# A change to a kernel

A Trainium2 kernel in Tile. Each change is traced through the code before it is run; then its result is given, and at the end why.

## The inputs

From the reference program:

~~~python
D_MODEL = 2048
BATCH = 1
SEQ = 512
DEPTH = 1
DEC_BATCH = 1
DEC_SEQ = 64
PAST_LEN = 512
CHUNK = 64
N_HEADS = 8
HEAD_DIM = 128
ATTN_W = N_HEADS * HEAD_DIM
CONV_GROUPS = 8
CONV_CH = D_MODEL - ATTN_W
CONV_WIDTH = 3
IN_COLS = 3 * ATTN_W + 3 * CONV_CH
D_FF = ((8 * D_MODEL + 3 * 256 - 1) // (3 * 256)) * 256
QBLOCK = 128
EPS = 1e-6
kernel_name = "stick_breaking_shortconv_hybrid_stream_step"
_drawn_inputs = setup_inputs
def setup_inputs(seed: int = 0) -> dict:
    key = jax.random.key(seed)
    ks = jax.random.split(key, 20)
    f32 = jnp.float32
    nrm = lambda k, shape, s: jax.random.normal(k, shape, f32) * s
    return {
        "x_prompt": nrm(ks[0], (BATCH, SEQ, D_MODEL), 1.0),
        "x_sample": nrm(ks[1], (DEC_BATCH, DEC_SEQ, D_MODEL), 1.0),
        "cache_k": nrm(ks[2], (DEPTH, DEC_BATCH, PAST_LEN, N_HEADS, HEAD_DIM), 1.0),
        "cache_v": nrm(ks[3], (DEPTH, DEC_BATCH, PAST_LEN, N_HEADS, HEAD_DIM), 1.0),
        "state_conv": nrm(ks[4], (DEPTH, DEC_BATCH, CONV_WIDTH - 1, CONV_CH), 1.0),
        "g_norm1": 1.0 + nrm(ks[5], (DEPTH, D_MODEL), 0.01),
        "w_in": nrm(ks[6], (DEPTH, D_MODEL, IN_COLS), D_MODEL ** -0.5),
        "g_q": 1.0 + nrm(ks[7], (DEPTH, HEAD_DIM), 0.01),
        "g_k": 1.0 + nrm(ks[8], (DEPTH, HEAD_DIM), 0.01),
        "conv_w": nrm(ks[9], (DEPTH, CONV_WIDTH, CONV_CH), CONV_WIDTH ** -0.5),
        "g_attn_out": 1.0 + nrm(ks[10], (DEPTH, ATTN_W), 0.01),
        "g_conv_out": 1.0 + nrm(ks[11], (DEPTH, CONV_CH), 0.01),
        "w_out": nrm(ks[12], (DEPTH, D_MODEL, D_MODEL), D_MODEL ** -0.5),
        "g_norm2": 1.0 + nrm(ks[13], (DEPTH, D_MODEL), 0.01),
        "w_gate": nrm(ks[14], (DEPTH, D_MODEL, D_FF), D_MODEL ** -0.5),
        "w_up": nrm(ks[15], (DEPTH, D_MODEL, D_FF), D_MODEL ** -0.5),
        "w_down": nrm(ks[16], (DEPTH, D_FF, D_MODEL), D_FF ** -0.5),
    }
def setup_inputs(seed=0):
    import zlib
    import numpy as np
    out = dict(_drawn_inputs(seed))
    spreads = {}
    factors = {'g_norm1': 3.739,
     'g_q': 8.0,
     'g_k': 5.404,
     'g_attn_out': 47.129,
     'g_conv_out': 43.536,
     'g_norm2': 31.593,
     'state_conv': 3.977}
    for name, (base, spread) in spreads.items():
        noise = np.random.default_rng([zlib.crc32(name.encode()), seed]).standard_normal(out[name].shape)
        drawn = base * np.exp(spread * noise) if base else spread * noise
        out[name] = __import__('jax').numpy.asarray(drawn.astype(out[name].dtype))
    for name, factor in factors.items():
        out[name] = (out[name] * factor).astype(out[name].dtype)
    return out
~~~

## The kernel

This version passes the check below. Parts that the changes do not touch are left out, as marked.

~~~python
import heapq
import math
from contextlib import ExitStack
import concourse.bass as bass
import concourse.tile as tile
from concourse import mybir
from concourse.masks import make_identity
from concourse._compat import with_exitstack
F32 = mybir.dt.float32
F32R = mybir.dt.float32r
AF = mybir.ActivationFunctionType
ALU = mybir.AluOpType
PSUM = bass.MemoryType.PSUM
P = 128
TP = 512
TS = 64
T = TP + TS
HALF = T // 2
HALVES = ((0, HALF), (HALF, T))
D = 2048
KD = D // P
NH = 8
AW = NH * P
# ... lines 24 to 28 left out
EPS = 1e-6
NEG = -1.0e30
QB = TP // P
NP = KD // 2
NFP = NFF // 2
DC = D // 256
SLOTS = 7
FORMS = 7
DOWN = (
    (0, 0, 3), (1, 0, 4), (2, 0, 5), (3, 0, 6), (4, 0, 5), (5, 0, 5), (6, 0, 7), (7, 0, 4), (0, 3, 7), (1, 4, 7),
    (7, 4, 8), (2, 5, 9), (4, 5, 10), (5, 5, 10), (0, 7, 12), (3, 6, 12), (1, 7, 12), (6, 7, 13), (7, 8, 14),
    (4, 10, 15), (2, 9, 15), (5, 10, 16), (0, 12, 17), (1, 12, 17), (3, 12, 17), (6, 13, 17), (7, 14, 17),
    (2, 15, 18), (4, 15, 18), (0, 17, 22), (1, 17, 22), (3, 17, 22), (6, 17, 22), (7, 17, 22), (5, 16, 22),
    (2, 18, 22), (4, 18, 22),
# ... lines 43 to 50 stand in the diff
    done, calls, gone = [0] * DC, [], 0
    for d, a, b in DOWN:
        assert done[d] == a and b <= gone + SLOTS
        done[d] = b
        calls.append([p + SLOTS for p in range(gone, min(done)) if p + SLOTS < NFP])
        gone = min(done)
    assert gone == NFP
    return calls
class Pipeline:
    def __init__(self):
        self.now, self.seq, self.heap = 0, 0, []
    def spawn(self, gen, delay=0):
        self.seq += 1
        heapq.heappush(self.heap, (self.now + delay, self.seq, gen))
    def run_due(self):
        while self.heap and self.heap[0][0] <= self.now:
            gen = heapq.heappop(self.heap)[2]
            try:
                self.spawn(gen, next(gen))
# ... lines 70 to 85 left out
):
    nc = tc.nc
    mm = nc.tensor.matmul
    xp, xs = x_prompt[0], x_sample[0]
    ck, cv = cache_k[0, 0], cache_v[0, 0]
    w_in, w_out, w_gate, w_up, w_down = w_in[0], w_out[0], w_gate[0], w_up[0], w_down[0]
    yp, ys = y_prompt[0], y_sample[0]
    kp, vp, ks, vs = k_prompt[0, 0], v_prompt[0, 0], k_sample[0, 0], v_sample[0, 0]
    ctx.enter_context(tc.manual_schedule(engines={mybir.EngineType.PE}))
    nc.scalar.preload_act_table_set("natural_log_exp_and_others")
    const = ctx.enter_context(tc.tile_pool(name="const", bufs=1, side="left"))
    wpool = ctx.enter_context(tc.tile_pool(name="wpool", bufs=2, side="left"))
    rpool = ctx.enter_context(tc.tile_pool(name="rpool", bufs=1, side="left"))
    tmp = tc.alloc_tile_pool(name="tmpa", bufs=2, side="left")
    rpad = ctx.enter_context(tc.tile_pool(name="rpad", bufs=1, side="right"))
    rpad.tile([P, 56], F32, name="rpad_t")
    ypool = tc.alloc_tile_pool(name="ypool", bufs=1, reuse_waits="tile", side="right")
    tpool = tc.alloc_tile_pool(name="tpool", bufs=1, reuse_waits="tile", side="right")
    xpool = tc.alloc_tile_pool(name="xpool", bufs=1, side="right")
    lpool = tc.alloc_tile_pool(name="lpool", bufs=1, reuse_waits="tile", side="left")
# ... lines 106 to 109 left out
    v_dram = tc.dram_tile([NH, P, 5, P], F32, name="v_dram")
    mixc_dram = tc.dram_tile([NG, P, 2, T], F32, name="mixc_dram")
    ps_pj = ctx.enter_context(tc.tile_pool(name="ps_pj", bufs=3, space=PSUM))
    ps_z = tc.alloc_tile_pool(name="ps_z", bufs=1, space=PSUM)
    def misc(name):
        return ps_z.tile([P, 512], F32, tag="misc", name=name, bufs=2)
# ... lines 116 to 123 left out
    UNITS = {n - NA: (kind, i, 0, NP) for n, (kind, i) in enumerate(HEADS_A)}
# ... lines 125 to 132 left out
    raw_tile = {"A": wpool.tile([P, 2, 2048], F32, tag="raw", name="raw_a", bufs=1)}
    def weight_raw(i):
        src, nk, ncol = specs[i]
        raw = raw_tile["A"][:, i % 2, : nk * ncol]
        return raw, raw.rearrange("p (k c) -> p k c", k=nk), src
    def weight_split(i):
        nk, ncol = specs[i][1:]
        hi = wpool.tile([P, 2048], F32R, tag="whi", name=f"whi{i}")[:, : nk * ncol]
        lo = wpool.tile([P, 2048], F32R, tag="wlo", name=f"wlo{i}")[:, : nk * ncol]
# ... lines 142 to 144 left out
        nc.scalar.copy(out=hi[:, a:b], in_=raw[:, a:b])
# ... lines 146 to 151 left out
    def split_weight(lo_eng):
        raw = raws[len(ready)]
        n = specs[len(ready)][1] * specs[len(ready)][2]
        hi, lo = weight_split(len(ready))
# ... lines 156 to 171 left out
    pipe = Pipeline()
# ... lines 173 to 178 left out
    def split(hi, lo, src, lo_eng=None):
        nc.scalar.copy(out=hi, in_=src)
        (lo_eng or nc.vector).tensor_tensor(out=lo, in0=src, in1=hi.bitcast(F32), op=ALU.subtract)
    def parts(name, bufs=2):
        t = tmp.tile([P, 2, HALF], F32R, tag="hl", name=name, bufs=bufs)
        return t[:, 0], t[:, 1]
    ident = const.tile([P, P], F32, name="ident")
    make_identity(nc, ident)
    oner = const.tile([P, P], F32R, name="oner")
# ... lines 188 to 211 left out
    def rsqrt_mean(dst, src, n, width):
        ms = tmp.tile([P, HALF], F32, tag="ms", name="ms", bufs=1)[:, :width]
        y = tmp.tile([P, HALF], F32, tag="acc", name="y", bufs=1)[:, :width]
        t = tmp.tile([P, HALF], F32, tag="t", name="t", bufs=1)[:, :width]
        nc.vector.tensor_scalar(out=ms, in0=src, scalar1=1.0 / n, scalar2=EPS, op0=ALU.mult, op1=ALU.add)
        nc.scalar.activation(out=y, in_=ms, func=AF.Ln)
        nc.scalar.activation(out=y, in_=y, func=AF.Exp, scale=-0.5)
        nc.vector.tensor_tensor(out=t, in0=y, in1=y, op=ALU.mult)
        nc.vector.scalar_tensor_tensor(out=t, in0=t, scalar=-0.5, in1=ms, op0=ALU.mult, op1=ALU.mult)
        nc.vector.scalar_tensor_tensor(out=dst, in0=t, scalar=1.5, in1=y, op0=ALU.add, op1=ALU.mult)
    def channel_sums(src_hi, src_lo, a, b, name):
        ps = misc(name)[:, : b - a]
        mm(ps, oner, src_hi, start=True, stop=False)
        mm(ps, oner, src_lo, start=False, stop=True)
        return ps
# ... lines 227 to 238 left out
    def source(n, c):
        kind, i, a, m = UNITS[n]
        if n >= 0:
            w = {"gate": w_gate, "up": w_up, "down": w_down}[kind]
            c0 = 2 * i * P + (c or 0) * P
        else:
            w, c0 = w_in, {"qk": c * AW + i * P, "v": 2 * AW + (2 * i + c) * P, "gb": 3 * AW + (2 * i + c) * P,
# ... lines 246 to 248 left out
    def load_columns(gone=(), one=False):
        free.extend(gone)
        while wanted and room(*wanted[0]) and (one or not hold):
            n, c = wanted.pop(0)
            one = False
            src, wide_, m = source(n, c)
            halves = room(n, c)
            for h in halves:
                free.remove(h)
            t = raw_tile[halves[0][0]]
            t = t[:, halves[0][1], :] if len(halves) == 1 else t.rearrange("p h e -> p (h e)")
            t = t[:, : 2 * m * wide_]
            nc.sync.dma_start(out=t.rearrange("p (k e) -> p k e", e=wide_), in_=src)
            if c is None:
                v = t.rearrange("p (j s h c) -> p j s h c", s=2, h=2, c=P)
                region[n, 0], region[n, 1] = (v[:, :, :, 0, :], halves), (v[:, :, :, 1, :], ())
            else:
                region[n, c] = t.rearrange("p (j s c) -> p j s c", s=2, c=P), halves
# ... lines 267 to 271 left out
        st, m, tt = unit[n], UNITS[n][3], nc.vector.tensor_tensor
# ... lines 273 to 283 left out
    def prepare(n, p_):
        st = unit.setdefault(n, {"summed": -1, "split": set()})
        m = UNITS[n][3]
        if p_ == 1:
            st["a11"], st["a12"] = (region[n, 0][0][:, :, q, :] for q in range(2))
        if p_ == 6:
            while st["summed"] not in (6, 3):
                one_sum(n)
        if p_ == 3:
            while st["summed"] != 3:
                one_sum(n)
        src = {1: "a11", 2: "a12", 3: "a12", 4: "a22", 5: "s1", 6: "a11", 7: "a21"}[p_]
        slot_turn[0] += 1
        whl = wpool.tile([P, 2, NP, P], F32R, tag=("whi", "wlo")[slot_turn[0] % 2], name="whl")[:, :, :m]
        split(whl[:, 0], whl[:, 1], st[src])
        operand[n, p_] = whl
        st["split"].add(p_)
        if n >= NGU:
            if p_ == 1:
                summing.append(n)
            if summing and p_ != 2:
                k = summing[0]
                if unit[k]["summed"] != 6 or p_ == 6:
                    one_sum(k)
                if unit[k]["summed"] == 3:
                    summing.pop(0)
            if p_ in (3, 4):
                st["gone"] = st.get("gone", 0) + 1
                if st["gone"] == 2:
                    load_columns(region.pop((n, 0))[1])
            return
        for c, need in enumerate(({1, 2, 6, 3}, {5, 7, 4})):
            if p_ in need and need <= st["split"]:
                load_columns(region.pop((n, c))[1])
    def one_sum(n):
        st = unit[n]
# ... lines 320 to 329 left out
    def frames(n, p_):
        kind, _, a, m = UNITS[n]
# ... lines 332 to 340 left out
    def run(n, p_, early=False):
        st = unit[n]
# ... lines 343 to 354 left out
        def add(c, i, ps, part=None):
# ... lines 356 to 375 left out
            x = ps_z.tile([P, 512], F32, tag="z0", name="psx2")[:, :HALF]
# ... lines 377 to 391 left out
        elif p_ == 5:
            multiply(st["y"], n, 5, False)
            st["u4"] = kept("acc")
            if early:
                done(0, 1, st["v"], st["u4"])
            if "w" in st:
                add(1, 1, None if later else st["w"], st["u4"])
                done(1, 1, st["w"], st["u4"])
        elif p_ == 3 and early:
            st["v"] = ps_pj.tile([P, HALF], F32, tag="pj", name="psv")
            multiply(st["v"], n, 3, True)
        elif p_ == 3:
            multiply(st["y"], n, 3, False)
            add(0, 1, st["y"])
            done(0, 1, st["y"])
        else:
            multiply(st["w"], n, 4, False)
            add(1, 0, st["w"], None if later else st["u2"])
            done(1, 0, st["w"], st["u2"])
            del unit[n]
    b11 = xpool.tile([P, NP, 2, HALF], F32R, name="b11")
    bod = xpool.tile([P, NP, 2, 2, HALF], F32R, name="bod")
    b12a = lpool.tile([P, NP - 1, 2, HALF], F32R, tag="rb", name="b12a")
# ... lines 415 to 421 stand in the diff
            t = b11[:, j]
        elif p_ in (2, 3):
            t = bod[:, j, p_ - 2]
        elif p_ in (5, 6):
            t = t12a[j][:, p_ - 5]
        else:
            t = t34a[j][:, {7: 0, 4: 1}[p_]]
        return t[:, 0, :], t[:, 1, :]
    R1 = None
    XCH = ((0, 1), (1, 2)) + tuple((k, k + 2) for k in range(2, KD, 2))
    xin, xsn = {}, {}
    def load_x(c):
        k0, k1 = XCH[c]
        j, o = k0 // 2, k0 % 2 * 4 * P
        if o == 0:
            xin[f"t{j}"] = tpool.tile([P, 8 * P], F32, tag=f"t{j}", name=f"xin{j}")
        xin[c] = xin[f"t{j}"][:, o : o + 4 * (k1 - k0) * P].rearrange("p (i c) -> p i c", i=4)
        nc.sync.dma_start(out=xin[c], in_=xp[:, k0 * P : k1 * P].rearrange("(i p) c -> p i c", p=P))
    def load_s(c):
        t = tmp.tile([P, 2, HALF], F32, tag="hl", name="xsn", bufs=3).rearrange("p i t -> p (i t)")
        xsn[c] = t[:TS, : 4 * P]
        nc.sync.dma_start(out=xsn[c], in_=xs[:, 4 * c * P : 4 * (c + 1) * P])
    stp = {}
    banks = {}
    def turn_x(kt):
# ... lines 447 to 458 left out
        if q == 0:
            stp[j] = ypool.tile([P, 2, T], F32, tag=f"y{j}", name=f"st{j}")
        st = stp[j]
        nc.scalar.copy(out=st[:, q, :TP], in_=psx)
# ... lines 463 to 466 left out
        if q == 0:
            for (a, b), d in zip(HALVES, (b11[:, j], b12a[:, j] if j < NP - 1 else b12b)):
                nc.scalar.activation(out=d[:, 0, :], in_=st[:, 0, a:b], func=AF.Copy, scale=g)
                nc.vector.scalar_tensor_tensor(out=d[:, 1, :], in0=st[:, 0, a:b], scalar=g, in1=d[:, 0, :].bitcast(F32),
                                               op0=ALU.mult, op1=ALU.subtract)
        else:
            s2 = st[:, 1, :].rearrange("p (i t) -> p i t", i=2)
            nc.vector.tensor_scalar(out=bod[:, j, :, 0, :], in0=s2, scalar1=g, scalar2=None, op0=ALU.mult)
            nc.vector.scalar_tensor_tensor(out=bod[:, j, :, 1, :], in0=s2, scalar=g, in1=bod[:, j, :, 0, :].bitcast(F32),
                                           op0=ALU.mult, op1=ALU.subtract)
    def x_sums(j, tag):
        st = stp[j]
        ev, od = st[:, 0], st[:, 1]
        ge, go = g1c[:, 2 * j : 2 * j + 1], g1c[:, 2 * j + 1 : 2 * j + 2]
        b11s = tmp.tile([P, HALF], F32, tag="ms", name="b11s", bufs=1)
        b22s = tmp.tile([P, HALF], F32, tag="t", name="b22s", bufs=1)
        nc.scalar.activation(out=b11s, in_=ev[:, :HALF], func=AF.Copy, scale=ge)
        nc.scalar.activation(out=b22s, in_=od[:, HALF:], func=AF.Copy, scale=go)
        ta, tb = (tmp.tile([P, 2, HALF], F32, tag=tag, name="tab", bufs=3 if tag == "hl" else 2) for _ in range(2))
        t1, t2, t3, t4 = ta[:, 0], ta[:, 1], tb[:, 0], tb[:, 1]
        nc.vector.scalar_tensor_tensor(out=t1, in0=ev[:, HALF:], scalar=ge, in1=b11s, op0=ALU.mult, op1=ALU.subtract)
        nc.gpsimd.tensor_tensor(out=t2, in0=b22s, in1=t1, op=ALU.subtract)
        nc.vector.scalar_tensor_tensor(out=t3, in0=ev[:, HALF:], scalar=ge, in1=b22s, op0=ALU.mult, op1=ALU.subtract)
        nc.vector.scalar_tensor_tensor(out=t4, in0=od[:, :HALF], scalar=go, in1=t2, op0=ALU.mult, op1=ALU.subtract)
        two = t12a[j] = tpool.tile([P, 2, 2, HALF], F32R, tag=f"t{j}", name=f"t12a_{j}")
# ... lines 492 to 543 stand in the diff
                        t = bod[:, kt // 2, i]
# ... lines 545 to 553 stand in the diff
                    psg = misc("ps_g1")
                    nc.tensor.transpose(psg[:, :KD], g1raw, ident[:KD, :KD])
# ... lines 556 to 616 stand in the diff
        for i in range(4):
            nc.tensor.transpose(pa[:, i * P : (i + 1) * P], E[:, i * P : (i + 1) * P], ident)
        ta = hl_tile("tok")[:, :TP]
        nc.scalar.copy(out=ta, in_=pa)
        ta = ta.rearrange("p (i d) -> p i d", d=P)
        nc.sync.dma_start(out=dst.rearrange("(i p) d -> p i d", p=P), in_=ta)
        if dram is not None:
            nc.sync.dma_start(out=dram[:, :4, :], in_=ta)
        yield 3
        pb = misc("tok_b")
        nc.tensor.transpose(pb[:, :P], E[:, T - P : T], ident)
        tb = hl_tile("tokz")[:, :P]
        nc.scalar.copy(out=tb, in_=pb[:, :P])
# ... lines 630 to 637 stand in the diff
    cstate = rpool.tile([P, 2, 2, NG], F32, name="cstate")
# ... lines 639 to 645 stand in the diff
        nc.scalar.activation(out=ms, in_=ss, func=AF.Identity, scale=1.0 / P, bias=epsc)
        nc.scalar.activation(out=y, in_=ms, func=AF.Ln)
        nc.scalar.activation(out=y, in_=y, func=AF.Exp, scale=-0.5)
        nc.scalar.activation(out=t, in_=y, func=AF.Square)
        nc.vector.scalar_tensor_tensor(out=t, in0=t, scalar=-0.5, in1=ms, op0=ALU.mult, op1=ALU.mult)
        nc.vector.scalar_tensor_tensor(out=t, in0=t, scalar=1.5, in1=y, op0=ALU.add, op1=ALU.mult)
        nc.vector.scalar_tensor_tensor(out=E[:, a:b], in0=E[:, a:b], scalar=col("gk") if c else gqs, in1=t,
                                       op0=ALU.mult, op1=ALU.mult)
        seen[n, c] = seen.get((n, c), 0) + 1
# ... lines 655 to 665 stand in the diff
            a_done(n, c, i, ps, part)
    def a_done(n, c, i, ps, part):
        kind, g = UNITS[n][:2]
        a, b = HALVES[i]
        if kind in ("v", "qk"):
            if (n, c) not in etile:
                etile[n, c] = e_tile(f"E{n}")
            E = etile[n, c]
            bank = ps
            if part is not None:
                nc.vector.tensor_tensor(out=E[:, a:b], in0=ps, in1=part, op=ALU.add)
                ps = E[:, a:b]
            nc.vector.tensor_tensor(out=E[:, a:b], in0=ps, in1=R1[:, a:b], op=ALU.mult)
            if kind == "qk":
                sq = hl_tile("sq")[:, :HALF] if c == i == 1 else bank
                s2 = tmp.tile([P, 2, HALF], F32R, tag="hl", name="s2", bufs=3)
                nc.scalar.activation(out=sq, in_=E[:, a:b], func=AF.Square)
                nc.scalar.copy(out=s2[:, 0], in_=sq)
                nc.vector.tensor_tensor(out=s2[:, 1], in0=sq, in1=s2[:, 0].bitcast(F32), op=ALU.subtract)
                pipe.spawn(normed(n, g, c, a, b, s2, E))
                return
            seen[n, c] = seen.get((n, c), 0) + 1
            if seen[n, c] == 2:
                h = 2 * g + c
                pipe.spawn(tokens(E, vp[:, h, :], vs[:, h, :], v_dram[h], 3 if n == -1 else 7))
            return
        if kind == "gh":
            if g not in ctile:
                ctile[g] = lpool.tile([P, UW - 2], F32, tag=f"c{g % 2}", name="c")
            cg = ctile[g]
# ... lines 696 to 705 stand in the diff
                nc.gpsimd.memset(utile[g][:, 0:2], 0.0)
                for r in range(2):
                    nc.gpsimd.tensor_copy(utile[g][:, TP + 2 + r : TP + 3 + r], col("st", r * NG + g))
            u = utile[g]
            if part is not None:
                t = hl_tile("ghs")[:, : b - a]
                nc.vector.tensor_tensor(out=t, in0=ps, in1=part, op=ALU.add)
            else:
                t = ps
            for p0, p1, o in pieces(a, b):
                nc.vector.tensor_tensor(out=u[:, p0 + 2 + o : p1 + 2 + o], in0=t[:, p0 - a : p1 - a],
                                        in1=cg[:, p0:p1], op=ALU.mult)
            seen[n] = seen.get(n, 0) + 1
            if seen[n] == 2:
                nc.gpsimd.tensor_copy(cstate[:, 0, :, g], u[:, TP : TP + 2])
                nc.gpsimd.tensor_copy(cstate[:, 1, :, g], u[:, UW - 2 : UW])
                nc.scalar.activation(out=cg, in_=u[:, 0 : UW - 2], func=AF.Copy, scale=col("cw", g))
                for r in (1, 2):
                    nc.vector.scalar_tensor_tensor(out=cg, in0=u[:, r : UW - 2 + r], scalar=col("cw", r * NG + g),
                                                   in1=cg, op0=ALU.mult, op1=ALU.add)
                for p0, p1, o in pieces(0, T):
                    nc.gpsimd.tensor_tensor(out=cg[:, p0 + o : p1 + o], in0=cg[:, p0 + o : p1 + o], in1=R1[:, p0:p1],
                                            op=ALU.mult)
            return
        g = 2 * g + c
        os_ = hl_tile("oc")
        o_, sq = os_[:, :HALF], os_[:, HALF:]
        m = tmp.tile([P, 2, HALF], F32R, tag="hl", name="mc", bufs=3)
        src = ps
        if part is not None:
            nc.vector.tensor_tensor(out=o_, in0=ps, in1=part, op=ALU.add)
            src = o_
        for p0, p1, o in pieces(a, b):
            nc.vector.tensor_tensor(out=o_[:, p0 - a : p1 - a], in0=src[:, p0 - a : p1 - a],
                                    in1=ctile[g][:, p0 + o : p1 + o], op=ALU.mult)
        if not accc:
            accc.append(rpool.tile([P, T], F32, tag="R", name="accc", bufs=2))
        if ("acc", i) not in seen:
            seen["acc", i] = 1
            nc.scalar.activation(out=accc[0][:, a:b], in_=o_, func=AF.Square)
        else:
            nc.scalar.activation(out=sq, in_=o_, func=AF.Square)
            nc.gpsimd.tensor_tensor(out=accc[0][:, a:b], in0=accc[0][:, a:b], in1=sq, op=ALU.add)
        nc.scalar.activation(out=m[:, 0], in_=o_, func=AF.Copy, scale=col("gc", g))
# ... lines 750 to 766 stand in the diff
    for n in range(2 - NA, -3):
        order += [(n + 1, 1), (n, 3), (n, 4), (n + 1, 2), (n + 1, 6), (n + 1, 7), (n + 1, 5)]
    order += [(-2, 1), (-3, 3), (-3, 4), (-2, 2), (-2, 6), (-2, 5), (-2, 3), (-1, 1), (-1, 2), (-1, 3),
              (-2, 7), (-2, 4), (-1, 6), (-1, 5), (-1, 7), (-1, 4)]
    early = {-NA, 1 - NA, -1}
    mixc = []
    for k_ in range(2, 4):
        prepare(*order[k_])
    for k_, (n, p_) in enumerate(order):
        run(n, p_, n in early)
        if k_ + 4 < len(order):
            prepare(*order[k_ + 4])
            if order[k_ + 4] in ((-2, 3), (-1, 6)):
                load_weight()
        if (n, p_) == (-1, 3):
            xpool.release()
            cpool = tc.alloc_tile_pool(name="cpool", bufs=1, reuse_waits="tile", side="right")
            mixc = cpool.tile([P, NG, 2, T], F32R, name="mixc")
# ... lines 785 to 788 left out
    free.clear()
    lpool.release()
    bpool = tc.alloc_tile_pool(name="bpool", bufs=1, reuse_waits="tile", side="left")
# ... lines 792 to 794 left out
    ws = bpool.tile([P, 384], F32, name="ws")
    kcT = bpool.tile([P, TP], F32, name="kcT")
    neg1r, trir = (bpool.tile([P, P], F32R, name=name) for name in ("neg1r", "trir"))
    m01, mneg = (bpool.tile([P, P], F32, name=name) for name in ("m01", "mneg"))
    s01, sneg = (bpool.tile([P, TS], F32, name=name) for name in ("s01", "sneg"))
    cV = bpool.tile([P, 4, P], F32, name="cV")
    vtok = bpool.tile([P, 5, P], F32, name="vtok")
    sph, spl = (bpool.tile([P, T], F32R, name=name) for name in ("sph", "spl"))
# ... lines 803 to 828 left out
    for j in range(NP):
        x2t.append(ypool.tile([P, 2, T], F32, tag=f"y{j}", name=f"x2_{j}"))
# ... lines 831 to 837 left out
    def out_proj(frame, R, after=None):
        for c in range(D // 256):
            whi, wlo = next_weight()
# ... lines 841 to 843 left out
                    ps = ps_pj.tile([P, HALF], F32, tag="pj", name="pjo")
# ... lines 845 to 849 left out
    Rc = rpool.tile([P, T], F32, tag="R", name="Rc", bufs=2)
    def group_scale(acc_, R, bufs):
        p_ = []
        for a, b in HALVES:
            s2 = tmp.tile([P, 2, HALF], F32R, tag="hl", name="s2g", bufs=bufs)
# ... lines 855 to 857 left out
        for s2, (a, b) in zip(p_, HALVES):
            ss = channel_sums(s2[:, 0], s2[:, 1], a, b, "ssg")
# ... lines 860 to 865 left out
        nc.scalar.copy(out=cst, in_=pst[:32, :P])
# ... lines 867 to 873 left out
    kw = dict(start=False, skip_group_check=True)
    bt = {}
    def open_b():
        bt["accA"] = rpool.tile([P, T], F32, tag="R", name="accA", bufs=2)
        hl = [tmp.tile([P, 2, HALF], dt, tag="hl", name="hbl", bufs=3).rearrange("p i t -> p (i t)") for dt in (F32, F32, F32R)]
# ... lines 879 to 891 left out
    def keys_cached():
        kc = misc("kc")
        for i in range(4):
            nc.tensor.transpose(kc[:, i * P : (i + 1) * P], cK[:, i, :], ident)
        nc.scalar.copy(out=kcT, in_=kc)
    width = (512, 384, 256)
    full = (512, 384, 384)
    def attend(h):
# ... lines 900 to 902 left out
        def scores(i):
            kk, q0 = slice(i * P, (i + 1) * P), i * P
            if i == 3:
                mm(zb[i], kf[:, kk], qf[:, q0:TP], stop=False, **kw)
                return
            for n, (a_, b_) in enumerate(((kh, qh), (kl, qh), (kh, ql))):
                mm(zb[i], a_[:, kk], b_[:, q0:TP], start=(n == 0), stop=False, skip_group_check=True)
        for b in (2, 1, 0):
            z[b] = ps_z.tile([P, 512], F32, tag=f"z{b}", name=f"z{b}")
# ... lines 912 to 919 left out
            for i in blocks:
                nc.gpsimd.tensor_tensor(out=pb[i][:, :P], in0=pb[i][:, :P], in1=m01, op=ALU.mult)
            split(ph[b], pl[b], pr[b][:, : width[b]])
            if b == 2:
                nc.gpsimd.tensor_tensor(out=pb[2][:, P:], in0=pb[2][:, P:], in1=pb[3], op=ALU.add)
                split(s1h, s1l, pb[2])
            if b == 1:
# ... lines 927 to 932 stand in the diff
            mm(zs[:, b * TS : b * TS + P], lk, qf[:, T - P : T], start=True, stop=True, skip_group_check=True)
        nc.scalar.copy(out=ws[:, TS:], in_=zs[:, TS : TS + 320])
        if h + 1 < NH:
            load_qk(h + 1)
        softplus(sp[:, :320], ws[:, TS:], sp[:, :320])
        nc.gpsimd.tensor_tensor(out=sp[:, 256:320], in0=sp[:, 256:320], in1=s01, op=ALU.mult)
        sums = sp[:, 320:]
        nc.gpsimd.tensor_copy(sums[:, 192:256], sp[:, 256:320])
        for b in (2, 1, 0):
            nc.gpsimd.tensor_tensor(out=sums[:, b * TS : (b + 1) * TS], in0=sums[:, (b + 1) * TS : (b + 2) * TS],
                                    in1=sp[:, (b + 1) * TS : (b + 2) * TS], op=ALU.add)
        split(sph, spl, sp)
# ... lines 945 to 968 stand in the diff
        mm(zb[2], trir, pl[2], stop=True, **kw)
        weights(2)
        yield 4
        mm(zb[1], trir, ph[1], stop=False, **kw)
        mm(zb[1], trir, pl[1], stop=False, **kw)
# ... lines 974 to 989 stand in the diff
        def mixed(ps, a, b):
# ... lines 991 to 1010 stand in the diff
            else:
# ... lines 1012 to 1022 stand in the diff
            pipe.spawn(attend(h))
            yield PERIOD
    pipe.spawn(group_scale(accc[0], Rc, 3))
    pipe.spawn(state_out())
    pipe.spawn(heads())
    out_proj(lambda k: (mixc[:, k, 0, :], mixc[:, k, 1, :]), Rc)
    pipe.flush()
# ... lines 1030 to 1032 left out
    tmp.release()
    tmp = tc.alloc_tile_pool(name="tmp", bufs=2, reuse_waits="tile", side="left")
    lpad = tc.alloc_tile_pool(name="lpad", bufs=1, side="left")
    lpad.tile([P, 64], F32, name="lpad_t")
    Ra = rpool.tile([P, T], F32, tag="R", name="Ra", bufs=2)
    pipe.spawn(group_scale(accA, Ra, 2))
# ... lines 1039 to 1041 left out
    h2z = h2pool.tile([P, 3 * KD - 3 * SB, HALF], F32R, tag="z", name="h2_z")
# ... lines 1043 to 1054 left out
    def after_b2(kt):
        for i, (a, b) in enumerate(HALVES):
            hi, lo = h2(kt, i)
            src = x2(kt)[:, a:b]
# ... lines 1059 to 1063 left out
            else:
                sq = tmp.tile([P, HALF], F32, tag="sq", name="sq2")
# ... lines 1066 to 1072 left out
    R2 = rpool.tile([P, T], F32, tag="R", name="R2", bufs=2)
    parts2 = []
    for i in range(2):
        sh, sl = parts("sq2")
        split(sh, sl, acc2[i])
        parts2.append((sh, sl))
    def row_scale2():
        for i, (a, b) in enumerate(HALVES):
            ss = channel_sums(*parts2[i], a, b, "ss2")
            rsqrt_mean(R2[:, a:b], ss, D, HALF)
    tpool.release()
    tpool = tc.alloc_tile_pool(name="tpool", bufs=1, reuse_waits="tile", side="right")
# ... lines 1085 to 1091 left out
    def ps_tile(name):
        turn[0] += 1
        if turn[0] % 2:
            return ps_pj.tile([P, HALF], F32, tag="pj", name=name)
        return ps_z.tile([P, 512], F32, tag=f"z{turn[0] // 2 % 3}", name=name)[:, :HALF]
    def frame_sums():
        for j in range(NP):
# ... lines 1099 to 1113 left out
            t34.append(ypool.tile([P, 2, 2, HALF], F32R, tag=f"y{j}", name=f"t34_{j}"))
# ... lines 1115 to 1123 left out
            t = tmp.tile([P, 2, HALF], F32R, tag="hl", name="form")
# ... lines 1125 to 1152 left out
            s = tmp.tile([P, HALF], F32, tag="sq", name="ut") if c == i else h2pool.tile([P, HALF], F32, tag="hx", name="ux", bufs=2)
# ... lines 1154 to 1164 left out
    def wide(kind, hold=None):
        pss = {}
        for kk in range(2):
            whi, wlo = next_weight()
# ... lines 1169 to 1189 left out
    w2pool = tc.alloc_tile_pool(name="w2pool", bufs=1, reuse_waits="tile", side="left")
    spool[0] = w2pool
    raw_tile["B"] = w2pool.tile([P, 2, 2048], F32, name="raw_b")
    load_columns([("B", 0), ("B", 1)])
    slots = {}
# ... lines 1195 to 1213 left out
    acc = {}
# ... lines 1215 to 1239 left out
        spare.append(lambda name=name, q=q: spare_tile(name, q))
# ... lines 1241 to 1256 left out
        slots[p] = [t[:, 2 * f : 2 * f + 2, :] for f in range(FORMS)]
        nc.sync.dma_start(out=t.bitcast(F32), in_=hid_dram[p].rearrange("f p t -> p f t"))
    def store_y(n, c, i):
        d = UNITS[n][1]
        src, cs, f0 = acc[d, c, i], slice((2 * d + c) * P, (2 * d + c + 1) * P), HALVES[i][0]
# ... lines 1262 to 1268 left out
        def work():
            yield 9
            po = misc("pot")[:, : 3 * P]
            for q in range(3):
                w = min(P, HALF - q * P)
                nc.tensor.transpose(po[:w, q * P : (q + 1) * P], src[:, q * P : q * P + w], ident)
            yield 3
            ob = src[:, : 2 * P].rearrange("p (i c) -> p i c", c=P)
            nc.scalar.copy(out=ob, in_=po[:, : 2 * P].rearrange("p (i c) -> p i c", c=P))
            obs = down["pool"].tile([r, P], F32, tag="obs", name="obs", bufs=2)
            nc.scalar.copy(out=obs, in_=po[:r, 2 * P :])
            yield 4
            if i == 0:
                nc.sync.dma_start(out=yp[: 2 * P, cs].rearrange("(i p) c -> p i c", p=P), in_=ob)
            else:
                put(f0, ob[:, 0, :])
                put(f0 + P, ob[:, 1, :])
            put(f0 + 2 * P, obs)
# ... lines 1287 to 1295 left out
    for k_, (n, p_) in enumerate(order):
# ... lines 1297 to 1339 left out
def kernel(**inputs):
# ... lines 1341 to 1347 left out
    for name in _INS:
        a = _np.ascontiguousarray(inputs[name])
        arrays[f"in_{name}_dram"] = a
        args.append(nc.dram_tensor(f"in_{name}_dram", a.shape, _mybir.dt.from_np(a.dtype), kind="ExternalInput").ap())
    for i, (shape, dtype) in enumerate(_OUTS):
        dt = _mybir.dt.from_np(_np.dtype(dtype))
        args.append(nc.dram_tensor(f"out_{i}_dram", shape, dt, kind="ExternalOutput").ap())
# ... lines 1355 to 1358 left out
~~~

## The check

Each version is built for the chip and then run in the instruction-level simulator with its race detector on. The run must end, and the outputs must be finite and agree with the reference within bounds. A version can fail by a data race, a semaphore race, a deadlock, NaN or inf, wrong values, a read of memory that it has not written, or a refusal by the build. The simulator fills memory that was never written with NaN and refuses most reads of bytes that still belong to an earlier tile. Tile gives a tile its slot at its first write; tiles of one tag take their slots in the order in which the code first writes them, while other ready work may be reordered; a deadlock over slots is found when the kernel is built. The race detector takes semaphore waits and drains, with what follows from them, as order. Queue order serves between TensorE's matmuls and transposes, except in the row-tile case below; on another engine it does not order a compute instruction's write after an earlier compute instruction's read, whatever the distance. It also counts as data races, when nothing orders them, two engines on one PSUM bank and 32-partition quadrant, reads included; two matmuls from different row tiles of one tiling mode into one bank and quadrant; and two Pool instructions in which different Q7 cores both read or both write the same 16 partitions, the cores being counted from each operand's start partition. A wait on an engine's compute instruction covers its earlier compute instructions. Most reads of SBUF or PSUM bytes last written under another tensor's name are refused, padding included.

## Change 1, to the kernel above

~~~diff
--- before.py
+++ after.py
@@ -43,8 +43,8 @@
 )
 HEADS_A = (
     ("gh", 0), ("gh", 1), ("qk", 0), ("gb", 0), ("qk", 1), ("gh", 2), ("qk", 2), ("gh", 3), ("qk", 3), ("gb", 1),
-    ("v", 1), ("gh", 4), ("qk", 4), ("gh", 5), ("qk", 5), ("gb", 2), ("v", 2), ("gh", 6), ("qk", 6), ("gh", 7),
-    ("gb", 3), ("qk", 7), ("v", 3),
+    ("gh", 4), ("qk", 4), ("gh", 5), ("qk", 5), ("gb", 2), ("v", 2), ("gh", 6), ("qk", 6), ("gh", 7), ("gb", 3),
+    ("qk", 7), ("v", 3),
 )
 NA = len(HEADS_A)
 def down_calls():
@@ -415,7 +415,8 @@
     b12b = lpool.tile([P, 2, HALF], F32R, tag="s1", name="b12b")
     vecs = lpool.tile([P, T + 4], F32, tag="u", name="vecs")
     vraw, g1raw = vecs[:, :P], vecs[:KD, P : 2 * P]
-    accx = rpool.tile([P, T], F32, tag="R", name="accx", bufs=2)
+    ssx = vecs[:, 2 * P : 2 * P + 45].rearrange("p (i c) -> p i c", i=5)
+    ssr, rst, nhalf = (vecs[:, o : o + 5] for o in (304, 312, 320))
     t12a, t34a = {}, {}
     def a_frame(p_, j):
         if p_ == 1:
@@ -492,52 +493,60 @@
         split(two[:, :, 0, :], two[:, :, 1, :], ta)
         t34a[j] = ypool.tile([P, 2, 2, HALF], F32R, tag=f"y{j}", name=f"t34a_{j}")
         split(t34a[j][:, :, 0, :], t34a[j][:, :, 1, :], tb)
-    def x_square(kt, eng):
-        st = stp[kt // 2][:, kt % 2, :]
-        sq = accx if kt == 0 else lpool.tile([P, T + 2], F32, tag="c1", name="sqx")[:, :T]
-        if eng is nc.scalar:
-            eng.activation(out=sq, in_=st, func=AF.Square)
+    def square(src, acc, eng):
+        if eng is nc.vector:
+            eng.scalar_tensor_tensor(out=src, in0=src, scalar=1.0, in1=src, op0=ALU.mult, op1=ALU.mult, accum_out=acc)
         else:
-            eng.tensor_tensor(out=sq, in0=st, in1=st, op=ALU.mult)
-        if kt:
-            nc.gpsimd.tensor_tensor(out=accx, in0=accx, in1=sq, op=ALU.add)
+            eng.activation(out=src, in_=src, func=AF.Square, accum_out=acc)
+    def x_squares(j):
+        for c in ((0, 1) if j == 0 else (j + 1,)):
+            for i in range(4):
+                square(xin[c][:, i, :], ssx[:, i, c : c + 1], nc.vector if i == 3 else nc.scalar)
     def store_x(j):
         nc.sync.dma_start(out=xt_dram[2 * j : 2 * j + 2].rearrange("k p t -> p k t"), in_=stp[j])
+    def e_tile(name):
+        return tmp.tile([P, 2, HALF], F32, tag="e", name=name).rearrange("p i t -> p (i t)")
+    def hl_tile(name):
+        return tmp.tile([P, 2, HALF], F32, tag="hl", name=name, bufs=3).rearrange("p i t -> p (i t)")
     LAG = 3
-    w0 = []
     with tc.manual_schedule(engines={mybir.EngineType.Activation, mybir.EngineType.DVE, mybir.EngineType.SP}):
-        for q in range(2):
-            w0.append((wpool.tile([P, 2048], F32R, tag="whi", name="whi"), wpool.tile([P, 2048], F32R, tag="wlo", name="wlo")))
+        wv = {}
         def raw0(q):
-            return raw_tile["A"][:, 1 - q // 2, q % 2 * 1024 : (q % 2 + 1) * 1024]
-        def load_w0(q):
+            return raw_tile["A"][:, q // 2, q % 2 * 1024 : (q % 2 + 1) * 1024]
+        def load_wv(v, q):
+            c0 = 2 * AW + 2 * v * P
             nc.sync.dma_start(out=raw0(q).rearrange("p (k c) -> p k c", k=4),
-                              in_=w_in[4 * q * P : 4 * (q + 1) * P, 2 * AW : 2 * AW + 2 * P].rearrange("(k p) c -> p k c", p=P))
-        def split_w0(q):
-            hi, lo = (t[:, q % 2 * 1024 : (q % 2 + 1) * 1024] for t in w0[q // 2])
+                              in_=w_in[4 * q * P : 4 * (q + 1) * P, c0 : c0 + 2 * P].rearrange("(k p) c -> p k c", p=P))
+        def split_wv(v, q):
+            if q % 2 == 0:
+                wv[v, q // 2] = [wpool.tile([P, 2048], F32R, tag=tag, name=tag) for tag in ("whi", "wlo")]
+            hi, lo = (t[:, q % 2 * 1024 : (q % 2 + 1) * 1024] for t in wv[v, q // 2])
             split(hi, lo, raw0(q))
         load_x(0)
         load_s(0)
         nc.sync.dma_start(out=g1raw, in_=g_norm1[0].rearrange("(r c) -> r c", c=P))
         load_x(1)
-        load_w0(0)
+        load_wv(0, 0)
         load_x(2)
         load_s(1)
         load_x(3)
-        load_w0(1)
+        load_wv(0, 1)
         load_x(4)
         load_s(2)
         load_x(5)
-        load_w0(2)
+        load_wv(0, 2)
         load_x(6)
         load_x(7)
-        load_w0(3)
+        load_wv(0, 3)
         load_x(8)
         load_s(3)
         nc.vector.memset(vraw, 0.0)
+        nc.vector.memset(vecs[:, 2 * P :], 0.0)
+        nc.vector.memset(ssx[TS:, 4, :], 1.0)
+        nc.vector.memset(nhalf, -0.5)
         v0ps = [[ps_pj.tile([P, HALF], F32, tag="pj", name="pj") if (c, i) != (1, 1) else
                  ps_z.tile([P, 512], F32, tag="z2", name="pjz")[:, :HALF] for i in range(2)] for c in range(2)]
-        def step0(kt):
+        def step0(v, banks_, kt):
             for c in range(2):
                 for i in range(2):
                     if kt % 2:
@@ -545,9 +554,12 @@
                     else:
                         t = b11[:, kt // 2] if i == 0 else b12a[:, kt // 2] if kt < KD - 2 else b12b
                     for n, (w_, x_) in enumerate(((0, 0), (1, 0), (0, 1))):
-                        w3 = w0[kt // 8][w_].rearrange("p (k c) -> p k c", k=8)
-                        mm(v0ps[c][i], w3[:, kt % 8, c * P : (c + 1) * P], t[:, x_, :], start=(kt == 0 and n == 0),
+                        w3 = wv[v, kt // 8][w_].rearrange("p (k c) -> p k c", k=8)
+                        mm(banks_[c][i], w3[:, kt % 8, c * P : (c + 1) * P], t[:, x_, :], start=(kt == 0 and n == 0),
                            stop=(kt == KD - 1 and n == 2))
+        def x_task(j):
+            x_squares(j)
+            x_sums(j, "e" if j < 2 else "hl")
         for kt in range(KD + LAG):
             if kt < KD:
                 if kt == 0:
@@ -556,61 +568,66 @@
                     nc.vector.tensor_copy(out=g1c, in_=psg[:, :KD])
                 turn_x(kt)
             if kt in (0, 4, 8, 12):
-                split_w0(kt // 4)
-            if kt == 6:
+                split_wv(0, kt // 4)
+            if kt in (2, 6, 10, 14):
+                square(xsn[kt // 4], ssx[:TS, 4, kt // 4 : kt // 4 + 1], nc.scalar)
+            if kt == 5:
+                load_wv(1, 0)
+                load_wv(1, 1)
                 load_vectors()
+            if kt == 13:
+                load_wv(1, 2)
+                load_wv(1, 3)
+            if kt % 2 == 0 and kt >= 2:
+                if kt <= KD:
+                    store_x(kt // 2 - 1)
+            if kt in (13, 15):
+                split_wv(1, (kt - 13) // 2)
+            if kt in (7, 11, 17):
+                x_task((kt - 7) // 4)
+            if kt >= LAG:
+                step0(0, v0ps, kt - LAG)
+        e0 = [e_tile(f"E0{c}") for c in range(2)]
+        for c in range(2):
+            for i, (a, b) in enumerate(HALVES):
+                if i:
+                    nc.scalar.copy(out=e0[c][:, a:b], in_=v0ps[c][i])
+                else:
+                    nc.vector.tensor_copy(out=e0[c][:, a:b], in_=v0ps[c][i])
+        v1ps = [[ps_z.tile([P, 512], F32, tag=f"z{i}", name="pjz")[:, :HALF] for i in range(2)],
+                [ps_pj.tile([P, HALF], F32, tag="pj", name="pj") for i in range(2)]]
+        load_columns([("A", 0)])
+        for kt in range(KD):
+            if kt in (1, 4):
+                split_wv(1, 2 + kt // 4)
+            if kt in (0, 3, 6, 9, 12):
+                x_task(3 + kt // 3)
+            if kt == 5:
                 load_columns([("A", 1)])
+            if kt == 10:
+                prepare(-NA, 1)
             if kt == 14:
-                for j in range(4):
-                    store_x(j)
-                load_columns([("A", 0)])
-            if kt == KD:
-                for j in range(4, 8):
-                    store_x(j)
-            if kt in (6, 9, 12, 15, 18):
-                x_sums((kt - 6) // 3, "e" if kt < 12 else "hl")
-            if kt < 8:
-                x_square(kt, nc.gpsimd)
-            if kt == 17:
-                prepare(-NA, 1)
-            if kt == 18:
                 prepare(-NA, 2)
-            if kt >= LAG:
-                step0(kt - LAG)
+            step0(1, v1ps, kt)
+            if kt == KD - 2:
+                nc.vector.reduce_sum(out=ssr, in_=ssx, axis=mybir.AxisListType.X)
+                nc.vector.tensor_scalar(out=ssr, in0=ssr, scalar1=1.0 / D, scalar2=EPS, op0=ALU.mult, op1=ALU.add)
+                nc.gpsimd.tensor_tensor(out=rst, in0=ssr, in1=nhalf, op=ALU.pow)
+                dg = [hl_tile("dg") for _ in range(2)]
+                dg = [dg[0][:, i * P : (i + 1) * P] for i in range(4)] + [dg[1][:, :TS]]
+                for i in range(5):
+                    n = P if i < 4 else TS
+                    nc.vector.tensor_scalar(out=dg[i][:n], in0=ident[:n, :n], scalar1=rst[:n, i : i + 1], scalar2=None,
+                                            op0=ALU.mult)
         turn_vectors()
-    def x_rest():
-        for j in range(5, NP):
-            x_sums(j, "hl")
-            yield 5
-        for kt in range(8, KD):
-            x_square(kt, nc.scalar)
-            yield 1
-        p_ = []
-        for a, b in HALVES:
-            sh, sl = parts("sqx", 3)
-            split(sh, sl, accx[:, a:b])
-            p_.append((sh, sl))
-        yield 14
-        for (sh, sl), (a, b) in zip(p_, HALVES):
-            ss = channel_sums(sh, sl, a, b, "ssx")
-            rsqrt_mean(R1[:, a:b], ss, D, HALF)
-        for work in waiting:
-            work()
-        waiting.clear()
-        ready1.append(True)
-        yield 2
-        for E in e0:
-            nc.vector.tensor_tensor(out=E, in0=E, in1=R1, op=ALU.mult)
-        for c in range(2):
-            pipe.spawn(tokens(e0[c], vp[:, c, :], vs[:, c, :], v_dram[c], 6 + 12 * c))
-    waiting, ready1 = [], []
-    def scaled(work):
-        if ready1:
-            work()
-        else:
-            waiting.append(work)
-    def e_tile(name):
-        return tmp.tile([P, 2, HALF], F32, tag="e", name=name).rearrange("p i t -> p (i t)")
+        R1 = rpool.tile([P, T], F32, tag="R", name="R1", bufs=2)
+        psr, psr2 = misc("ps_r1"), misc("ps_r1s")
+        for i in range(5):
+            n = P if i < 4 else TS
+            dst = psr[:, i * P : (i + 1) * P] if i < 4 else psr2[:, :TS]
+            mm(dst, oner.bitcast(F32)[:n, :], dg[i][:n], start=True, stop=True)
+        nc.vector.tensor_copy(R1[:, :TP], psr)
+        nc.vector.tensor_copy(R1[:, TP:], psr2[:, :TS])
     def tokens(E, dst, dst_s, dram, lag):
         yield lag
         pa = misc("tok_a")
@@ -630,8 +647,6 @@
         nc.sync.dma_start(out=dst_s, in_=tb[TS:, :])
         if dram is not None:
             nc.sync.dma_start(out=dram[:, 4, :], in_=tb)
-    def hl_tile(name):
-        return tmp.tile([P, 2, HALF], F32, tag="hl", name=name, bufs=3).rearrange("p i t -> p (i t)")
     UW = T + 4
     ctile, utile, etile, seen = {}, {}, {}, {}
     accc = []
@@ -639,7 +654,7 @@
     def pieces(a, b):
         return ((a, min(b, TP), 0),) + (((TP, b, 2),) if b > TP else ())
     def normed(n, h, c, a, b, s2, E):
-        yield 13
+        yield 17
         ms = ss = channel_sums(s2[:, 0], s2[:, 1], a, b, "ss")
         yt = hl_tile("yt")
         y, t = yt[:, :HALF], yt[:, HALF:]
@@ -655,11 +670,11 @@
         if seen[n, c] == 2:
             nc.sync.dma_start(out=qk_dram[h, c], in_=E)
             if c:
-                pipe.spawn(tokens(E, kp[:, h, :], ks[:, h, :], None, 10))
+                pipe.spawn(tokens(E, kp[:, h, :], ks[:, h, :], None, 8 if n == -2 else 20))
     def a_finish(n, c, i, ps, part):
         if UNITS[n][0] == "gb" and c == i == 0:
             def later():
-                yield 6
+                yield 12
                 a_done(n, c, i, ps, part)
             pipe.spawn(later())
         else:
@@ -696,10 +711,8 @@
             seen[n, i] = seen.get((n, i), 0) + 1
             if seen[n, i] == 1:
                 nc.vector.tensor_tensor(out=cg[:, a:b], in0=ps, in1=part, op=ALU.add)
-                def twice():
-                    nc.vector.tensor_tensor(out=cg[:, a:b], in0=cg[:, a:b], in1=R1[:, a:b], op=ALU.mult)
-                    nc.gpsimd.tensor_tensor(out=cg[:, a:b], in0=cg[:, a:b], in1=R1[:, a:b], op=ALU.mult)
-                scaled(twice)
+                nc.vector.tensor_tensor(out=cg[:, a:b], in0=cg[:, a:b], in1=R1[:, a:b], op=ALU.mult)
+                nc.gpsimd.tensor_tensor(out=cg[:, a:b], in0=cg[:, a:b], in1=R1[:, a:b], op=ALU.mult)
                 return
             if g not in utile:
                 utile[g] = lpool.tile([P, UW], F32, tag="u", name="u")
@@ -750,17 +763,16 @@
         nc.vector.scalar_tensor_tensor(out=m[:, 1], in0=o_, scalar=col("gc", g), in1=m[:, 0].bitcast(F32),
                                        op0=ALU.mult, op1=ALU.subtract)
         nc.sync.dma_start(out=mixc_dram[g][:, :, a:b], in_=m.bitcast(F32))
-    e0 = [e_tile(f"E0{c}") for c in range(2)]
+    e1 = [lpool.tile([P, UW - 2], F32, tag=f"c{c}", name="E1")[:, :T] for c in range(2)]
     for c in range(2):
         for i, (a, b) in enumerate(HALVES):
-            if i:
-                nc.scalar.copy(out=e0[c][:, a:b], in_=v0ps[c][i])
-            else:
-                nc.vector.tensor_copy(out=e0[c][:, a:b], in_=v0ps[c][i])
+            nc.vector.tensor_tensor(out=e1[c][:, a:b], in0=v1ps[c][i], in1=R1[:, a:b], op=ALU.mult)
+        pipe.spawn(tokens(e1[c], vp[:, 2 + c, :], vs[:, 2 + c, :], v_dram[2 + c], 4 + 5 * c))
     raw_tile["B"] = lpool.tile([P, 2, 2048], F32, tag="rb", name="raw_b")
     load_columns([("B", 0), ("B", 1)])
-    R1 = rpool.tile([P, T], F32, tag="R", name="R1", bufs=2)
-    pipe.spawn(x_rest(), 1)
+    for c in range(2):
+        nc.vector.tensor_tensor(out=e0[c], in0=e0[c], in1=R1, op=ALU.mult)
+        pipe.spawn(tokens(e0[c], vp[:, c, :], vs[:, c, :], v_dram[c], 24 + 8 * c))
     order = [(-NA, 1), (-NA, 2), (1 - NA, 1), (1 - NA, 2), (-NA, 3), (-NA, 6), (-NA, 5), (1 - NA, 3), (-NA, 7), (-NA, 4),
              (1 - NA, 6), (1 - NA, 5), (1 - NA, 7), (2 - NA, 1), (1 - NA, 4), (2 - NA, 2), (2 - NA, 6), (2 - NA, 7),
              (2 - NA, 5)]
@@ -927,6 +939,8 @@
                 nc.gpsimd.tensor_tensor(out=pb[1][:, P:], in0=pb[1][:, P:], in1=pb[2], op=ALU.add)
                 split(s0h, s0l, pb[1])
             yield 3 if b else 1
+            if h == 0 and b == 1:
+                keys_cached()
         zs = misc("zs")
         for b in (4, 3, 2, 1, 0):
             lk = kf[:, T - P : T] if b == 4 else kcT[:, b * P : (b + 1) * P]
@@ -945,24 +959,24 @@
         yield 8
         if h + 1 < NH:
             keys_cached()
-        yield 1
-        cz = misc("cz")
-        mm(cz[:, :320], trir, sph[:, :320], start=True, stop=False, skip_group_check=True)
-        mm(cz[:, :320], trir, spl[:, :320], stop=False, **kw)
-        mm(cz[:, :256], neg1r, sph[:, 320:], stop=False, **kw)
-        mm(cz[:, :256], neg1r, spl[:, 320:], stop=True, **kw)
-        nc.gpsimd.memset(ws[:, :TS], 0.0)
-        nc.vector.tensor_tensor(out=ws[:, TS:], in0=cz[:, :320], in1=ws[:, TS:], op=ALU.add)
-        nc.vector.scalar_tensor_tensor(out=ws[:, 320:], in0=ws[:, 320:], scalar=0.0, in1=sneg,
-                                       op0=ALU.min, op1=ALU.add)
-        nc.scalar.activation(out=ws[:, TS:], in_=ws[:, TS:], func=AF.Exp)
+        def sample_weights():
+            cz = misc("cz")
+            mm(cz[:, :320], trir, sph[:, :320], start=True, stop=False, skip_group_check=True)
+            mm(cz[:, :320], trir, spl[:, :320], stop=False, **kw)
+            mm(cz[:, :256], neg1r, sph[:, 320:], stop=False, **kw)
+            mm(cz[:, :256], neg1r, spl[:, 320:], stop=True, **kw)
+            nc.gpsimd.memset(ws[:, :TS], 0.0)
+            nc.vector.tensor_tensor(out=ws[:, TS:], in0=cz[:, :320], in1=ws[:, TS:], op=ALU.add)
+            nc.vector.scalar_tensor_tensor(out=ws[:, 320:], in0=ws[:, 320:], scalar=0.0, in1=sneg,
+                                           op0=ALU.min, op1=ALU.add)
+            nc.scalar.activation(out=ws[:, TS:], in_=ws[:, TS:], func=AF.Exp)
         def weights(b):
             for i in ((2, 3) if b == 2 else (b,)):
                 nc.vector.scalar_tensor_tensor(out=zb[i][:, :P], in0=zb[i][:, :P], scalar=0.0, in1=mneg,
                                                op0=ALU.min, op1=ALU.add)
             nc.scalar.activation(out=pr[b][:, : full[b]], in_=z[b][:, : full[b]], func=AF.Exp)
             split(ph[b], pl[b], pr[b][:, : width[b]])
-        yield 2
+        yield 3
         mm(zb[3], trif, pb[3], stop=False, **kw)
         mm(zb[2][:, P:], neg1f, pb[3], stop=False, **kw)
         mm(zb[2], trir, ph[2], stop=False, **kw)
@@ -974,16 +988,12 @@
         mm(zb[1][:, P:], neg1r, s1h, stop=False, **kw)
         mm(zb[1][:, P:], neg1r, s1l, stop=True, **kw)
         weights(1)
-        yield 3
+        yield 4
         mm(zb[0], trir, ph[0], stop=False, **kw)
         mm(zb[0], trir, pl[0], stop=False, **kw)
         mm(zb[0][:, P:], neg1r, s0h, stop=False, **kw)
         mm(zb[0][:, P:], neg1r, s0l, stop=True, **kw)
         weights(0)
-        os_ = misc("os")
-        for b in range(5):
-            lv = vtok[:, 4, :] if b == 4 else cV[:, b, :]
-            mm(os_[:, :P], lv, ws[:, b * TS : b * TS + P], start=(b == 0), stop=(b == 4))
         hi, lo = mixa[h]
         ga, accA = col("ga", h), bt["accA"]
         sq = [tmp.tile([P, HALF], F32, tag=tag, name="sqa", bufs=1) for tag in ("ms", "t")]
@@ -991,20 +1001,29 @@
             nc.scalar.activation(out=hi[:, a:b], in_=ps, func=AF.Copy, scale=ga)
             nc.vector.scalar_tensor_tensor(out=lo[:, a:b], in0=ps, scalar=ga, in1=hi[:, a:b].bitcast(F32),
                                            op0=ALU.mult, op1=ALU.subtract)
-        mixed(os_[:, TS:P], TP, T)
-        nc.scalar.activation(out=sq[1][:, TP - HALF :], in_=os_[:, TS:P], func=AF.Square)
-        yield 1
+        yield 2
         vh, vl = bt["vh"], bt["vl"]
         po = misc("po")
         mm(po[:, 384:512], vtok[:, 3, :], pb[3], start=True, stop=False, skip_group_check=True)
         for i in (2, 1, 0):
             for n, (a_, b_) in enumerate(((vh, ph), (vl, ph), (vh, pl))):
                 mm(po[:, i * P : 512], a_[i], b_[i][:, : 512 - i * P], stop=(i == 0 and n == 2), **kw)
-            if i:
+            if i == 2:
+                yield 1
+                sample_weights()
+                yield 2
+            elif i == 1:
                 yield 3
         mixed(po, 0, TP)
         nc.scalar.activation(out=sq[0], in_=po[:, :HALF], func=AF.Square)
         nc.scalar.activation(out=sq[1][:, : TP - HALF], in_=po[:, HALF:], func=AF.Square)
+        yield 1
+        os_ = misc("os")
+        for b in range(5):
+            lv = vtok[:, 4, :] if b == 4 else cV[:, b, :]
+            mm(os_[:, :P], lv, ws[:, b * TS : b * TS + P], start=(b == 0), stop=(b == 4))
+        mixed(os_[:, TS:P], TP, T)
+        nc.scalar.activation(out=sq[1][:, TP - HALF :], in_=os_[:, TS:P], func=AF.Square)
         for q, (a, b) in enumerate(HALVES):
             if h == 0:
                 nc.gpsimd.tensor_copy(accA[:, a:b], sq[q])
@@ -1012,11 +1031,9 @@
                 nc.gpsimd.tensor_tensor(out=accA[:, a:b], in0=accA[:, a:b], in1=sq[q], op=ALU.add)
         if h + 1 < NH:
             load_v(h + 1)
-    PERIOD = 28
+    PERIOD = 29
     def heads():
-        yield 7
-        keys_cached()
-        yield 2
+        yield 9
         open_b()
         yield 3
         for h in range(NH):
~~~

### Trace

1. Hunks in order.
- `HEADS_A` loses `("v", 1)`, so `NA` is 22.
- `accx` goes. `ssx`, `ssr`, `rst`, `nhalf` become columns of `vecs`.
- `x_square` becomes `square`/`x_squares`, in place with `accum_out`. `e_tile` and `hl_tile` move up.
- `w0` becomes `wv[v, half]`, and `raw0` is renumbered. `step0` takes a bank set.
- A second loop computes v unit 1 into `v1ps` (tags z0, z1, pj, pj). `x_rest` and `scaled` go.
- `R1` is made from diagonals `dg` (tag "hl") and five matmuls into `psr`, `psr2`.
- Lags change to 17, 20/8 and 12. `e1` uses tags c0, c1.
- In `attend`, `keys_cached`, `sample_weights` and `os_` move. `PERIOD` becomes 29.

2. Do the statistics columns fit and hold written bytes? `vecs` has T+4 = 580 columns. `ssx` is 256..300, `ssr` 304..308, `rst` 312..316 and `nhalf` 320..324. `memset(vecs[:, 2 * P :], 0.0)` covers them all. `XCH` has 9 chunks; `x_squares(0)` takes 0 and 1, and `x_squares(7)` takes 8. Sample rows fill i = 4, columns 0..3, on 64 partitions. The other 64 rows hold 1.0, so `pow` sees 9/2048 plus `EPS` there. Rows below 64 keep zero in columns 4..8. Every element `reduce_sum` reads is written.

3. Which tasks run? First loop: kt 7, 11, 17 give j = 0, 1, 2. Second: kt 0, 3, 6, 9, 12 give 3..7. All eight run, and `reduce_sum` at kt 14 follows.

4. Does in-place squaring destroy an x chunk before its transpose? j = 0 at kt 7 squares chunks for k = 0, 1; j = 1 at kt 11 squares k = 2, 3; j = 2 at kt 17 squares k = 4, 5. The `turn_x` calls came earlier. `t12a[j]`, on the same tag `t{j}`, is first written after the squares, inside `x_sums`.

5. The same question for `xsn`. `square(xsn[kt // 4], ...)` at kt 2 overwrites a tile holding four k columns, 0..3. If `turn_x(3)` transposes its own sample column, it reads squares. The deciding lines 447-458 are left out; `banks = {}` fits a group of transposes kept in a bank, but this cannot be settled here.

6. Raw weight reuse. `load_wv(1, 0)` and `(1, 1)` at kt 5 overwrite quarters split at kt 0 and 4. `load_wv(1, 2)` and `(1, 3)` at kt 13 follow splits at kt 8 and 12. `load_columns([("A", 0)])` follows splits at kt 13 and 15; A1 at kt 5 follows those at kt 1 and 4. Each load comes after the last reader.

7. Weight slots, two per tag. `wv[1,0]` at kt 13 needs `wv[0,0]`, last used by step 7 at kt 10. `wv[1,1]`, second loop kt 1, needs `wv[0,1]`, last used at kt 18. `prepare(-NA, 1)` at kt 10 takes one tag's `wv[1,0]` slot, free after step 7. `prepare(-NA, 2)` at kt 14 takes the other tag's. No cycle in PE order.

8. PSUM. `v0ps` holds three pj and z2. `v1ps` wants z0, z1 and two pj. The `e0` copies that free pj precede it. `psr` and `psr2` are the two misc slots. The 64-row matmul is the only writer of `psr2`, so it does not share a bank with the 128-row ones. Each `start=True` in `psr` clears bits, not data, as the Trainium skill's PSUM page states, and nothing accumulates on those columns later.

9. R1 values. `dg[i]` is ident scaled by `rst`. Ones transposed times the diagonal put `rst` of token i·128+t in every partition; the sample part is [64, 64] into 64 columns. `oner` is read as F32 under its own name. This gives the row scale. `gpsimd.tensor_tensor(op=ALU.pow)` touches SBUF only, so the ban on PSUM is kept. The Trainium skill does not say whether that ALU op exists on Pool.

10. In the printed lines, tag "R" formerly ran accx, R1, accc, Rc, accA, Ra, R2 over two slots. It now starts at R1, and each successor still waits for the tile two before it: Rc for R1, accA for accc. The alternation remains.

11. Tags e, c, u. `x_sums` uses "e" for j = 0, 1, then `e0` takes both slots. `e0` tokens finish their transposes at ticks 27 and 35; the old path through `x_rest` finished later. `e1` finishes near ticks 7 and 12; c0 is next written at gh0's finish, during the seventh product. Tick count per product is in left-out lines. `vecs` is last read before `utile` takes "u".

12. Lag of `later()`, 6 to 12: one gb bank is read later. A next matmul into that bank must wait for that read. Which product next takes the bank is in lines 356-391, left out; nothing printed forms a cycle.

13. Attend at `PERIOD` 29, counting printed yields. Zs is at 7, next keys at 15, z2 at 18, z1 at 22, z0 at 26, po with i=2 at 28, cz at 29, i=1 at 31, i=0 at 34, os at 35. Head h+1 rewrites block 2 at 29, block 1 at 32, block 0 at 35 and `ws` at 36. Every reader is emitted first: 28 < 29, 31 < 32, 34 < 35, 35 < 36. `sph`/`spl` are read at 29 and rewritten at 36.

14. Misc banks there: po lives 28..34 while cz takes the other slot; os follows at 35 and zs at 36. Two slots serve. `sq[1]` is filled at 34 and 35 before the accumulation into `accA`. `load_v(h + 1)` still follows the last read of `vtok` and `cV`.

15. `keys_cached` for h = 0 now runs at tick 6, just before zs at tick 7; a read of `kcT` follows the copy by Tile's dependency. For h > 0 it remains at tick 15 of the previous head, after zs read the old `kcT`.

16. v coverage: `wv[0]` gives heads 0, 1; `wv[1]` gives 2, 3 with tokens to `v_dram[2 + c]`; v units 2 and 3 give 4..7. All eight are written. The tail n = -3, -2, -1 is still gb, qk, v, so the lag test on -2 hits qk 7.

17. Weighing: no printed line fails. The riskiest new access is the in-place square of `xsn` at kt 2, which rests on unseen `turn_x`; next is Pool `pow`. The riskiest visible one, block rewrites across heads, closes by the tick order of step 13. The forecast is a pass.

Verdict before the run: it passes the check (chance of passing: 70 in 100).

### Result

The version passed the check. It also gave the right result on a Trainium2 chip.

## Why change 1 passed

A near version deadlocked:

~~~text
DeadlockException: Deadlock detected!
Tile u_1334 (needed by I-1335, InstMemset from kernel.py::720) is waiting for a slot of tag 'u' (without tag= or offset=, a tile's tag is its name) of pool 'lpool' (bufs=1); all of that tag's slots are held by vecs_117.
Tile t34a_0_336 (needed by I-337, InstTensorCopy from kernel.py::180) is waiting for a slot of tag 'y0' of pool 'ypool' (bufs=1); all of that tag's slots are held by st0_171.
Tile psx10_404 (needed by I-405, InstMatmult from kernel.py::459) is waiting for a slot of tag 'z0' of pool 'ps_z' (bufs=1); all of that tag's slots are held by psx8_356.
[cut]
~~~

From that version to this one:

~~~diff
--- before.py
+++ after.py
@@ -541,6 +541,6 @@
         load_x(8)
         load_s(3)
-        nc.vector.memset(vecs, 0.0)
-        nc.vector.memset(ssx[:, :4, :], 0.0)
+        nc.vector.memset(vraw, 0.0)
+        nc.vector.memset(vecs[:, 2 * P :], 0.0)
         nc.vector.memset(ssx[TS:, 4, :], 1.0)
         nc.vector.memset(nhalf, -0.5)
@@ -579,4 +579,7 @@
                 load_wv(1, 2)
                 load_wv(1, 3)
+            if kt % 2 == 0 and kt >= 2:
+                if kt <= KD:
+                    store_x(kt // 2 - 1)
             if kt in (13, 15):
                 split_wv(1, (kt - 13) // 2)
@@ -594,9 +597,5 @@
         v1ps = [[ps_z.tile([P, 512], F32, tag=f"z{i}", name="pjz")[:, :HALF] for i in range(2)],
                 [ps_pj.tile([P, HALF], F32, tag="pj", name="pj") for i in range(2)]]
-        for j in range(4):
-            store_x(j)
         load_columns([("A", 0)])
-        for j in range(4, 8):
-            store_x(j)
         for kt in range(KD):
             if kt in (1, 4):
~~~

The dangerous spot is the storing of the `st` tiles. `t34a[j]` takes tag `y{j}` from `stp[j]`, so its first write waits until `store_x(j)` has read `st`. Activation, DVE and SP run in written order under `manual_schedule`.

In the near version the stores stood after the first loop. The message says `t34a_0` waits for tag `y0`, held by `st0`. From the code, the rest of the ring is likely this (the message is cut): `store_x(0)` sits on SP behind `load_wv(1, 2)` of kt 13. That load overwrites the raw quarter read by `split_wv(0, 2)` of kt 8. That split stands behind the stuck `split` of `x_task(0)`, kt 7. The waits on `psx8` and `vecs` are then likely consequences.

Here `store_x(kt // 2 - 1)` issues store 0 at kt 2 and store 1 at kt 4, before tasks 0 and 1 at kt 7 and 11. The last store, 7, is at kt 16. Both loads at kt 13 then need only splits of kt 8 and 12.

The old kernel stored at kt 14, after `x_sums(0)` at kt 6. The last raw-tile load before those stores on SP, into half A1 and written at kt 6 just ahead of that task, needed splits of kt 0 and 4, which precede the task. The deciding rule comes from the code and the message.

The trace in hindsight. The forecast was right. No printed line shows a step false. Step 11's "during the seventh product" is unsupported, though: the call that finishes gh0's first quarter (`c` and `i` both 0), which may write c0 earlier, is in left-out lines. Recounted, the weight slots (7), token ticks (11) and attend ticks (13, 14) hold on the printed yields.

No step tested what decided the case: the trace never mentions `store_x`, and step 7 checks cycles only "in PE order", not SP against Activation. Step 4 follows tag `t{j}` but not `y{j}`.

Steps 5, 11 and 12 rested partly on left-out lines. The pass settles the doubts of step 5 (squaring `xsn` at kt 2) and step 9 (`ALU.pow` on Pool), the chip result included.

To carry over. When stores or loads move on an engine scheduled in written order, list for each tile that reuses a tag the old tile's last reader, and check that no earlier entry on that reader's queue waits for work behind the new tile's first write.
